# A change to a kernel

A Trainium2 kernel in raw Bass. Each change is traced through the code before it is run; then its result is given, and at the end why.

## The inputs

From the reference program:

~~~python
D_MODEL = 1024
BATCH = 1
SEQ = 256
DEPTH = 2
HEAD_DIM = 64
MIX_WIDTH = D_MODEL
MOBA_HEADS = 6
MLSTM_HEADS = 4
SWA_Q_HEADS = 6
SWA_KV_HEADS = 2
MOBA_WIDTH = MOBA_HEADS * HEAD_DIM
MLSTM_WIDTH = MLSTM_HEADS * HEAD_DIM
SWA_Q_WIDTH = SWA_Q_HEADS * HEAD_DIM
SWA_KV_WIDTH = SWA_KV_HEADS * HEAD_DIM
MOBA_BLOCK = 256
MOBA_TOPK = 3
MOBA_Q_CHUNK = 64
MLSTM_CHUNK = 64
CONV_WIDTH = 4
SWA_WINDOW = 128
ROPE_THETA = 10000.0
D_FF = 4 * D_MODEL
NORM_EPS = 1e-6
IN_SPLITS = (MOBA_WIDTH, MOBA_WIDTH, MOBA_WIDTH, SWA_Q_WIDTH, SWA_KV_WIDTH, SWA_KV_WIDTH, 2 * MLSTM_WIDTH, MLSTM_WIDTH, MLSTM_WIDTH, MLSTM_HEADS, MLSTM_HEADS)
IN_WIDTH = sum(IN_SPLITS)
RET_HEADS = D_MODEL // 128
RET_QK_DIM = 64
RET_V_DIM = 128
RET_QK = RET_HEADS * RET_QK_DIM
RET_V = RET_HEADS * RET_V_DIM
CHUNK = 128
ROPE_BASE = 10000.0
POOL_WINDOWS = (2, 4, 8, 16)
POOL_GROUPS = len(POOL_WINDOWS)
POOL_DIM = D_MODEL // 2
POOL_GROUP_DIM = POOL_DIM // POOL_GROUPS
N_BRANCH = 2
N_MOD = 6
def setup_inputs(seed=0):
    out = dict(first_inputs(seed))
    for name, value in second_inputs(seed + 1).items():
        if name != "x":
            out[name + "_2"] = value
    return out
def setup_inputs(seed=0):
    import zlib
    import numpy as np
    out = dict(_drawn_inputs(seed))
    spreads = {}
    factors = {'conv_b': 4.173,
     'igate_b': 35.783,
     'mlstm_norm': 4.624,
     'moba_q_norm': 8.0,
     'moba_k_norm': 8.0,
     'swa_q_norm': 8.0,
     'swa_k_norm': 8.0,
     'swa_sinks': 3.728,
     'b_ada_2': 8.0,
     'norm1_2': 8.0,
     'pool_scale_2': 6.306,
     'norm2_2': 8.0,
     'final_norm_2': 8.151}
    for name, (base, spread) in spreads.items():
        noise = np.random.default_rng([zlib.crc32(name.encode()), seed]).standard_normal(out[name].shape)
        drawn = base * np.exp(spread * noise) if base else spread * noise
        out[name] = __import__('jax').numpy.asarray(drawn.astype(out[name].dtype))
    for name, factor in factors.items():
        out[name] = (out[name] * factor).astype(out[name].dtype)
    return out
~~~

## The kernel

This version passes the check below. Parts that the changes do not touch are left out, as marked.

~~~python
from contextlib import ExitStack
import concourse.bass as bass
from concourse import mybir
F32 = mybir.dt.float32
F32R = mybir.dt.float32r
ACT = mybir.ActivationFunctionType
ALU = mybir.AluOpType
AX = mybir.AxisListType.X
ds = bass.ds
P = 128
D = 1024
S = 256
KT = D // P
LAYERS = 2
# ... lines 15 to 34 left out
MOD = 6 * KT
ADA_GROUP = 512
# ... lines 37 to 50 left out
ADA_UNITS = 4
ADA_PLAN = {
    ("A", 0): (0, 7, lambda q: 4 + q * 28 // 24 if q < 24 else 32 + (q - 24) * 25 // 32),
    ("A", 1): (7, 7, lambda q: 4 + q * 28 // 24 if q < 24 else 32 + (q - 24) * 25 // 32),
    ("P", 0): (14, 2, None),
    ("F", 0): (16, 4, lambda q: 5 + q * 52 // 32),
    ("P", 1): (20, 2, None),
    ("F", 1): (22, 2, lambda q: 6 + 2 * q),
}
P_LOADS = (3, 4, 5, 12, 13, 16, 18, 22)
def ada_loads(stage):
    g0, n, at = ADA_PLAN[stage]
    if stage[0] == "P":
        return [(p, g0 * ADA_UNITS + i) for i, p in enumerate(P_LOADS)]
    return [(NS + i if i < 3 else at(2 * i - 5) + 1 + NS, g0 * ADA_UNITS + i) for i in range(n * ADA_UNITS)]
def ada_tiles(stage):
    g0, n, at = ADA_PLAN[stage]
    beside = {}
    for q in range(8 * n):
        beside.setdefault(at(q), []).append(8 * g0 + q)
    return beside
# ... lines 72 to 77 stand in the diff
N_ACC = [sum(6 if v in TILE_NORMS else 3 for v in range(n)) for n in range(10)]
V_LN1, V_LN2, V_N1, V_N2, V_FIN, V_C, V_CONVB, V_PSC, V_CONVW = 0, 16, 32, 48, 64, 72, 80, 88, 96
V_BADA, V_MLN, V_HN = 128, 224, 228
VECS = 236
K_ID, K_ONE, K_BLK, K_COS, K_SIN = 0, 128, 256, 384, 640
K_MT, K_SEL, K_PAIR = 896, 1152, 1664
K_DEC, K_CNT = 896, 2944
NCON = 3008
N_MASK, N_DEC, NCONST = 1920, 2688, 4800
def shape_constants():
    import numpy as np
    f = np.float32
    c = np.zeros((P, NCONST), f)
    p = np.arange(P)
    t = np.arange(S)
    c[:, K_ID:K_ID + P] = np.eye(P, dtype=f)
# ... lines 94 to 115 left out
class Chain:
    def __init__(self, eng, sem, base):
        self.eng, self.sem, self.base, self.n = eng, sem, base, 0
    def done(self, ins):
        ins.then_inc(self.sem, 1)
        self.n += 1
        return self.n
    def wait(self, mark):
        self.eng.wait_ge(self.sem, self.base + mark)
    def link(self, ins):
        self.wait(self.done(ins))
def program(nc, consts, x, ln1, w_in, conv_w, conv_b, igate_b, fgate_b, mlstm_norm, moba_q_norm, moba_k_norm,
# ... lines 128 to 131 left out
    with ctx:
        def sb(name, shape, dt=F32, stack=ctx):
            return stack.enter_context(nc.sbuf_tensor(name, shape, dt))
        def sem(name):
            return ctx.enter_context(nc.semaphore(name))
# ... lines 137 to 147 left out
        with ExitStack() as beside_y:
            ada = sb("ada", [P, 3, 2, ADA_GROUP], F32, beside_y)
            ada_acc = sb("ada_acc", [P, 2, ADA_GROUP], F32, beside_y)
        y2 = sb("y2", [P, KT, 2, S], F32R)
        sqt = sb("sqt", [P, 2, 2, S])
        ssq = sb("ssq", [P, 2, S])
        rstd = sb("rstd", [P, W])
        var = sb("var", [P, S])
        rs_tmp = sb("rs_tmp", [P, S])
        rstd2 = sb("rstd2", [P, S])
        vecT = sb("vecT", [P, VECS])
        modT = sb("modT", [P, LAYERS * MOD])
        nx = sb("nx", [P, LAYERS, KT])
        nx2 = sb("nx2", [P, LAYERS, KT])
        gate_b = sb("gate_b", [4, 4])
        sinkrow = sb("sinkrow", [1, 12])
        sink = sb("sink", [P, 12])
# ... lines 165 to 171 stand in the diff
        with ExitStack() as mlp:
            u2 = sb("u2", [P, MLP_UP, 2, S], F32R, mlp)
            ru = sb("ru", [P, 2, 2 * S], F32, mlp)
        with ExitStack() as ffn:
            sb("under_gt", [P, 22 * 2 * S], F32, ffn)
            gt = sb("gt", [P, 2, W], F32, ffn)
            upv = sb("upv", [P, 2, W], F32, ffn)
        with ExitStack() as ends:
            xtok = sb("xtok", [P, 2, D], F32, ends)
            rows = sb("rows", [P, 2, P], F32, ends)
        with ExitStack() as last:
            sb("under_hf", [P, 22 * 2 * S + 4 * W], F32, last)
            hf = sb("hf", [P, KT, S], F32, last)
        with ExitStack() as mix_a:
            proj = sb("proj", [P, 22, S], F32, mix_a)
            with ExitStack() as first_steps:
# ... lines 188 to 233 left out
        ident = con[:, K_ID:K_ID + P]
# ... lines 235 to 239 left out
        vec = lambda at: vecT[:, at:at + 1]
        ln1_of = lambda l: lambda k: vec(V_LN1 + l * KT + k)
        ln2_of = lambda l: lambda k: vec(V_LN2 + l * KT + k)
        nx_of = lambda l: lambda k: nx[:, l, k:k + 1]
        nx2_of = lambda l: lambda k: nx2[:, l, k:k + 1]
        mod_of = lambda l, at, n=1: modT[:, l * MOD + at:l * MOD + at + n]
        acc = ctx.enter_context(nc.psum_tensor("acc", [P, 4, 512], F32))
        mx = ctx.enter_context(nc.psum_tensor("mx", [P, 4, 512], F32))
        halves = lambda bank: bank.rearrange("p (a t) -> p a t", a=2)
        landed = [sem(f"landed{j}") for j in range(NS)]
        zeroed = sem("zeroed")
        hi_ready = sem("hi_ready")
        lo_ready = sem("lo_ready")
        slab_used = sem("slab_used")
        bank_done = sem("bank_done")
        chunk_done = sem("chunk_done")
# ... lines 256 to 262 stand in the diff
        n_hi = sem("n_hi"); n_sq = sem("n_sq"); n_acc = sem("n_acc"); h_ready = sem("h_ready")
        n_ss = sem("n_ss"); n_var = sem("n_var"); n_ln = sem("n_ln"); n_rs = sem("n_rs")
        nx_ready = sem("nx_ready")
        chain_boot = sem("chain_boot")
        chain_n = sem("chain_n")
        chain_a = [sem(f"chain_a{l}") for l in range(LAYERS)]
        chain_b = [sem(f"chain_b{l}") for l in range(LAYERS)]
        chain_d = sem("chain_d")
        chain_ada = sem("chain_ada")
        u_small = sem("u_small"); d_small = sem("d_small"); u_pos = sem("u_pos"); u_relu = sem("u_relu"); u_sq = sem("u_sq"); u_hi_ready = sem("u_hi_ready"); u_ready = sem("u_ready")
        g_scaled = sem("g_scaled"); g_silu = sem("g_silu"); g_up = sem("g_up"); g_prod = sem("g_prod")
        g_hi = sem("g_hi"); g_ready = sem("g_ready")
        m_ready = sem("m_ready")
        v_t = sem("v_t"); v_sb = sem("v_sb")
        qk_sq = sem("qk_sq"); qk_ss = sem("qk_ss"); qk_r = sem("qk_r"); qk_ln = sem("qk_ln"); qk_s = sem("qk_s")
        qk_e = sem("qk_e"); qk_n = sem("qk_n"); qk_rot = [sem(f"qk_rot{n}") for n in range(2)]; qk_sin = sem("qk_sin"); qk_rope = sem("qk_rope")
        swp_sb = sem("swp_sb")
# ... lines 280 to 316 left out
        def _(sp):
# ... lines 318 to 325 left out
            def load_ada(e):
                g, part = divmod(e, ADA_UNITS)
                if e >= 3:
                    sp.wait_ge(ada_sum, e - 2)
# ... lines 330 to 332 left out
            def partner_rows(dst, src, done):
                for at in range(0, P, HD):
                    for a, b in ((at, at + HD // 2), (at + HD // 2, at)):
                        sp.dma_start(dst[a:a + HD // 2], src[b:b + HD // 2]).then_inc(done, 16)
# ... lines 337 to 343 left out
            for l in range(LAYERS):
                i = a0[l]
                e0 = l * A_PROJ
                pending = ada_loads(("A", l))
# ... lines 348 to 388 left out
            for l in range(LAYERS):
# ... lines 390 to 416 left out
                pending = ada_loads(("F", l))
# ... lines 418 to 453 left out
        def _(act):
# ... lines 455 to 461 left out
            def rsqrt_seed(r, x, ln_done, done, n):
                nc.scalar.activation(r, x, ACT.Ln).then_inc(ln_done, 1)
                act.wait_ge(ln_done, n + 1)
                nc.scalar.activation(r, r, ACT.Exp, scale=-0.5).then_inc(done, 1)
# ... lines 466 to 482 left out
            def norm_seed(v, width=S):
                act.wait_ge(n_var, v + 1)
# ... lines 485 to 501 left out
            for l in range(LAYERS):
# ... lines 503 to 518 left out
                def spread_exp():
                    act.wait_ge(f_uc, l + 1)
                    nc.scalar.activation(ebc[:], mx[:, 0], ACT.Copy).then_inc(f_bcsb, 1)
                    if l == 0:
                        act.wait_ge(s_con, 32)
                        act.wait_ge(s_mask, 16)
                        nc.scalar.activation(ident_r[:], ident, ACT.Copy)
                        nc.scalar.activation(masks[:], mask_raw[:], ACT.Copy).then_inc(m_ready, 1)
                def conv_silu():
                    act.wait_ge(cv_ready, l + 1)
                    if l == 0:
                        nc.scalar.activation(cact[:], vecT[:, V_C:V_C + KT], ACT.Silu).then_inc(c_silu, 1)
# ... lines 531 to 733 left out
            for l in range(LAYERS):
# ... lines 735 to 760 left out
                def gated_high(q):
                    act.wait_ge(b_gt, l * 4 + q + 1)
                    if q == 0:
                        act.wait_ge(ada_out, (16, 22)[l])
# ... lines 765 to 892 left out
        def _(dve):
# ... lines 894 to 901 left out
            def refine(c, r, x, t):
                c.link(V.tensor_tensor(t, r, r, ALU.mult))
                c.link(V.scalar_tensor_tensor(t, t, -0.5, x, ALU.mult, ALU.mult))
                c.link(V.scalar_tensor_tensor(r, t, 1.5, r, ALU.add, ALU.mult))
            cn = Chain(dve, chain_n, 0)
            def shift_columns(shift):
                both = shift.unsqueeze(2).to_broadcast([P, KT, 2])
                cn.link(V.tensor_copy(h_hi[:, :, S:], both))
# ... lines 910 to 919 left out
            def square_tile(v, k):
                dve.wait_ge(n_sq, N_SQ[v] + k + 1)
                if k >= 2:
                    if k >= 4:
                        dve.wait_ge(n_acc, N_ACC[v] + k - 3)
                    V.tensor_tensor(ssq[:, k % 2], ssq[:, k % 2], sqt[:, k % 2, 0], ALU.add).then_inc(n_acc, 1)
# ... lines 926 to 935 left out
            def norm_squares(v, b):
                dve.wait_ge(n_sq, N_SQ[v] + b + 1)
                if b:
                    if b > 1:
                        dve.wait_ge(n_acc, N_ACC[v] + b - 1)
                    V.tensor_tensor(ssq[:], ssq[:], sqt[:, b % 2], ALU.add).then_inc(n_acc, 1)
            def norm_var(v, width=S):
                dve.wait_ge(n_ss, v + 1)
                V.tensor_scalar(var[:, 0:width], mx[:, 0, 0:width], D * EPS, None, ALU.add).then_inc(n_var, 1)
            def norm_root(v, width=S):
                dve.wait_ge(n_rs, v + 1)
                refine(cn, rstd[:, 0:width], var[:, 0:width], rs_tmp[:, 0:width])
            def norm_rstd(v, width=S):
                norm_var(v, width)
                norm_root(v, width)
            ca = Chain(dve, chain_ada, 0)
# ... lines 952 to 966 stand in the diff
                        dve.wait_ge(ada_sum, e)
                    else:
                        ca.wait(ca.n)
                    ins = V.scalar_tensor_tensor(o, ada[:, e % 3, part], w, o, ALU.mult, ALU.add)
                if part:
# ... lines 972 to 989 stand in the diff
                                       ALU.add, ALU.mult).then_inc(nx_ready, 1)
            boot = Chain(dve, chain_boot, 0)
            boot.done(V.memset(head_eps[:], HD * EPS))
            boot.done(V.memset(mean_eps[:], EPS))
            boot.done(V.memset(rstd[:, S:], 1.0))
            def tokens_turned(b):
                dve.wait_ge(boot_t, b + 1 + (b >= 2))
                V.tensor_copy(xT[:, 2 * b:2 * b + 2].rearrange("p k t -> p (k t)"), mx[:, b]).then_inc(x_ready, 2 if b < 3 else 4)
# ... lines 998 to 1003 stand in the diff
                boot.done(V.tensor_scalar(vecT[:, V_MLN:VECS], acc[:, 3, V_MLN:VECS], float(HD) ** 0.5, None, ALU.mult))
                boot.link(V.tensor_copy(sink[:], acc[:, 3, 256:268]))
                boot.link(V.tensor_scalar(negsink[:], sink[:], -1.0, None, ALU.mult))
                dve.wait_ge(s_small, 48)
            tokens_turned(0)
            dve.wait_ge(boot_t, 3)
            V.tensor_scalar(vecT[:, 0:V_LN2], acc[:, 3, 256:256 + V_LN2], float(D) ** 0.5, None, ALU.mult).then_inc(vec_ready, 1)
            dve.wait_ge(vec_ready, 1)
            tokens_turned(2)
            tokens_turned(3)
            low_tile(0, 0, ln1_of(0))
            low_tile(0, 1, ln1_of(0))
            lo_upto(0)
            dve.wait_ge(x_second, 1)
            for k in range(2, KT):
                low_tile(0, k, ln1_of(0))
# ... lines 1020 to 1022 left out
            for l in range(LAYERS):
# ... lines 1024 to 1026 left out
                def gates_to_sbuf():
                    at = A_AT[C_GATES]
                    dve.wait_ge(slab_used, p0 + at + 1)
                    c.done(V.tensor_tensor(gi[:], acc[0:4, at % 3, 0:S], rstd[0:4, 0:S], ALU.mult))
                    V.tensor_tensor(gf[:], acc[32:36, at % 3, 0:S], rstd[32:36, 0:S], ALU.mult).then_inc(ap_ev, 1)
                    dve.wait_ge(ap_ev, e0 + at + 1)
                def gates_biased():
                    c.wait(c.n)
                    c.done(V.tensor_scalar(gi[:], gi[:], gate_b[:, l:l + 1], None, ALU.add))
                    c.link(V.tensor_scalar(gf[:], gf[:], gate_b[:, 2 + l:3 + l], None, ALU.add))
                    V.scalar_tensor_tensor(g_a[:], gf[:], -1.0, gf[:], ALU.mult, ALU.min).then_inc(f_abs, 1)
                    dve.wait_ge(f_abs, l + 1)
                def gate_maxima():
                    dve.wait_ge(f_ln, l + 1)
                    c.link(V.scalar_tensor_tensor(gf[:], gf[:], 0.0, g_a[:], ALU.min, ALU.subtract))
                    c.link(V.tensor_tensor_scan(g_F[:], ones4[:], gf[:], 0.0, ALU.mult, ALU.add))
                    c.link(V.tensor_tensor(g_u[:], gi[:], g_F[:], ALU.subtract))
                    V.tensor_tensor_scan(g_M[:], ones4[:], g_u[:], 0.0, ALU.mult, ALU.max).then_inc(f_M, 1)
                    dve.wait_ge(f_M, l + 1)
                    V.tensor_tensor(g_G[:], g_F[:], g_M[:], ALU.add).then_inc(f_G, 1)
# ... lines 1047 to 1058 left out
                def convolve(j):
                    for k in range(4):
# ... lines 1061 to 1065 left out
                        ins = V.scalar_tensor_tensor(cv[:, k, j:], src[:, 0:S - j], vec(V_CONVW + l * 16 + (3 - j) * 4 + k), cv[:, k, j:],
                                                     ALU.mult, ALU.add)
                        if j < 3 or k < 3:
                            marks[k] = c.done(ins)
# ... lines 1070 to 1075 left out
                def head_norm(g):
                    dve.wait_ge(qk_s, l * 5 + g + 1)
                    r = rr[:, g % 2]
                    c.link(V.scalar_tensor_tensor(seed2[:], seed2[:], -0.5, rv[:, g % 2], ALU.mult, ALU.mult))
                    c.link(V.scalar_tensor_tensor(r, seed2[:], 1.5, r, ALU.add, ALU.mult))
# ... lines 1081 to 1085 left out
                def rope(g):
# ... lines 1087 to 1090 left out
                    c.link(V.tensor_tensor(pair, pair, cos2, ALU.mult))
                    dve.wait_ge(qk_sin, l * 5 + g + 1)
                    V.tensor_tensor(pair, pair, r3, ALU.add).then_inc(qk_rope, 1)
                    dve.wait_ge(qk_rope, l * 5 + g + 1)
                def arguments(h):
# ... lines 1096 to 1101 left out
                    V.scalar_tensor_tensor(marg[:, i, 0:S], mbc[:, h], nucol[:, h:h + 1], con[:, K_MT:K_MT + S],
                                           ALU.add, ALU.add)
                    V.scalar_tensor_tensor(marg[:, i, S:384], mbc[:, h, P:S], nucol[:, 4 + h:5 + h], con[:, K_MT:K_MT + P],
                                           ALU.add, ALU.add).then_inc(ml_arg, 1)
# ... lines 1106 to 1118 left out
                def ml_bounded():
                    dve.wait_ge(ml_d, l + 1)
                    dve.wait_ge(f_bcsb, l * 3 + 3)
                    c.link(V.tensor_tensor(m_d, m_d, ebc[:], ALU.max))
                def ml_variance():
                    dve.wait_ge(ml_ss, l + 1)
                    V.scalar_tensor_tensor(m_v, m_d, HD * EPS, mx[:, 0], ALU.mult, ALU.add).then_inc(ml_v, 1)
# ... lines 1126 to 1138 left out
                def maxima(j):
# ... lines 1140 to 1142 left out
                    c.link(V.tensor_reduce(st_mx[:, i], mx[:, 0:2, 0:384].rearrange("p n (b k) -> p n b k", b=3), AX, ALU.max))
                    c.link(V.tensor_tensor(st_mx[:, i, :, 1:2], st_mx[:, i, :, 1:2], st_mx[:, i, :, 2:3], ALU.max))
# ... lines 1145 to 1152 left out
                def probabilities(j):
                    i = j % 2
                    dve.wait_ge(at_e, l * 6 + j + 1)
                    if PAIRS[j] >= 3:
                        c.link(V.tensor_tensor(st_den[:, i], st_den[:, i], st_es[:, i], ALU.add))
                    c.link(V.reciprocal(st_rec[:, i], st_den[:, i]))
# ... lines 1159 to 1169 left out
                def residual(b):
# ... lines 1171 to 1175 left out
                    V.tensor_tensor(pair, acc[:, b].rearrange("p (c t) -> p c t", c=2), pair, ALU.add).then_inc(x_ready, 2)
                    dve.wait_ge(x_ready, 8 * (l * 2 + 1) + 2 * b + 2)
                c.done(V.memset(ones4[:], 1.0))
# ... lines 1179 to 1297 left out
                c.link(V.tensor_tensor(rstd2[:], rstd[:, 0:S], rstd[:, 0:S], ALU.mult))
# ... lines 1299 to 1302 left out
                ada_beside = beside(("A", l))
                for j in range(MLP_UP // 2):
# ... lines 1305 to 1310 left out
                    V.tensor_tensor(ru[:, j % 2].rearrange("p (c t) -> p c t", c=2), acc[:, b:b + 2, 0:S], sqt[:, 0],
                                    ALU.add).then_inc(u_pos, 1)
# ... lines 1313 to 1324 left out
                for d in range(32):
# ... lines 1326 to 1332 left out
                    if s == 3:
# ... lines 1334 to 1338 left out
                        c.link(V.tensor_tensor(t, mx[:, 1 + n % 3, 0:S], sqt[:, n % 2, 1], ALU.add))
                        c.link(V.tensor_tensor(t, t, rstd2[:], ALU.mult))
                        V.tensor_tensor(xT[:, n], t, xT[:, n], ALU.add).then_inc(x_ready, 1)
# ... lines 1342 to 1346 left out
            for l in range(LAYERS):
# ... lines 1348 to 1354 left out
                def rope2(g):
# ... lines 1356 to 1359 left out
                    c.link(V.tensor_tensor(pair, pair, cos2, ALU.mult))
                    dve.wait_ge(b_sin, l * 4 + g + 1)
                    V.tensor_tensor(pair, pair, r3, ALU.add).then_inc(b_rope, 1)
# ... lines 1363 to 1372 left out
                def gated(q):
# ... lines 1374 to 1376 left out
                    c.link(V.scalar_tensor_tensor(b_tmp[:], b_tmp[:], -0.5, bv[:], ALU.mult, ALU.mult))
                    c.link(V.scalar_tensor_tensor(rb[:], b_tmp[:], 1.5, rb[:], ALU.add, ALU.mult))
                    c.link(V.tensor_tensor(rb[:], mx[:, 2], rb[:], ALU.mult))
# ... lines 1380 to 1386 left out
                def pooled(g):
                    dve.wait_ge(bp_sh, e0 + B_PIN + g + 1)
                    src = projb[:, B_PIN + g, 0:S]
                    c.link(V.tensor_copy(pad[:, 0, 16:], src))
                    for n in range(g + 1):
                        a, b = n % 2, 1 - n % 2
                        step = 1 << n
                        c.link(V.tensor_tensor(pad[:, b, 16:], pad[:, a, 16:], pad[:, a, 16 - step:16 + S - step], ALU.add))
                    sums = pad[:, (g + 1) % 2, 16:]
                    cnt = con[:, K_CNT + 16 * g:K_CNT + 16 * (g + 1)]
                    c.done(V.tensor_tensor(few[:], sums[:, 0:16], cnt, ALU.mult))
                    c.link(V.scalar_tensor_tensor(src[:, 16:], sums[:, 16:], 1.0 / (2 << g), src[:, 16:], ALU.mult, ALU.subtract))
                    V.tensor_tensor(src[:, 0:16], few[:], src[:, 0:16], ALU.subtract).then_inc(b_pool, 1)
                    dve.wait_ge(b_pool, l * 4 + g + 1)
                def pool_scaled(g):
# ... lines 1402 to 1404 left out
                    c.link(V.tensor_scalar(h_hi[:, g, 0:S], mx[:, g, 0:S], psc, None, ALU.mult))
# ... lines 1406 to 1413 left out
                def pool_merged(j):
# ... lines 1415 to 1420 left out
                    V.tensor_tensor(ap2, ap2, ar2, ALU.add).then_inc(b_ap, 1)
# ... lines 1422 to 1428 left out
                def norm_gain2():
                    dve.wait_ge(ada_out, (16, 22)[l])
                    V.scalar_tensor_tensor(nx2[:, l], mod_of(l, 4 * KT, KT), 1.0, vecT[:, V_N2 + l * KT:V_N2 + (l + 1) * KT],
                                           ALU.add, ALU.mult).then_inc(nx_ready, 1)
                    dve.wait_ge(nx_ready, (2, 4)[l])
                def residual2(j):
                    dve.wait_ge(slab_used, b_out0[l] + j + 1)
                    V.scalar_tensor_tensor(xT[:, j], acc[:, j % 4, 0:S], mod_of(l, 2 * KT + j), xT[:, j],
                                           ALU.mult, ALU.add).then_inc(x_ready, 1)
                    dve.wait_ge(x_ready, 8 * v + j + 1)
                g0 = ADA_PLAN["P", l][0]
                lo_upto(p0 + 2)
                c.done(V.memset(pad[:], 0.0))
# ... lines 1442 to 1445 left out
                ada_product(8 * g0 + 0)
                to_sbuf(0, 1, 2)
                ada_product(8 * g0 + 1)
                ada_product(8 * g0 + 2)
                lo_upto(p0 + 8)
                ada_product(8 * g0 + 3)
                lo_upto(p0 + 9)
                to_sbuf(3, 4)
                lo_upto(p0 + 10)
                ada_product(8 * g0 + 4)
                to_sbuf(5, 6)
                rope2(0)
                lo_upto(p0 + 11)
                to_sbuf(7)
                ada_product(8 * g0 + 5)
                ada_product(8 * g0 + 6)
# ... lines 1462 to 1467 stand in the diff
                rope2(2)
                to_sbuf(11, 12)
                ada_product(8 * g0 + 8)
                to_sbuf(13)
                ada_product(8 * g0 + 9)
                lo_upto(p0 + 18)
# ... lines 1474 to 1480 stand in the diff
                ada_product(8 * g0 + 11)
                to_sbuf(17)
                decayed(0)
                lo_upto(p0 + 22)
                ada_product(8 * g0 + 12)
                lo_upto(p0 + 24)
                to_sbuf(18, 19)
                lo_upto(p0 + 27)
                to_sbuf(20)
                ada_product(8 * g0 + 13)
                to_sbuf(21)
# ... lines 1492 to 1500 stand in the diff
                decayed(2)
                decayed(3)
                lo_upto(p0 + 31)
                to_sbuf(26)
                pooled(0)
                to_sbuf(27)
                pooled(1)
                lo_upto(p0 + 32)
                to_sbuf(28)
                gated(0)
                lo_upto(p0 + 34)
                to_sbuf(29)
                gated_low(0)
                to_sbuf(30)
                pooled(2)
                lo_upto(p0 + 35)
# ... lines 1517 to 1601 left out
                ada_beside = beside(("F", l))
                for u in range(22):
# ... lines 1604 to 1614 left out
                    V.scalar_tensor_tensor(up[:, 0:S], up[:, 0:S], up[:, S:S + 1], gate[:, 0:S], ALU.add, ALU.mult).then_inc(g_prod, 1)
# ... lines 1616 to 1622 left out
                if l == 0:
                    dve.wait_ge(ada_out, 16)
# ... lines 1625 to 1627 left out
                for d in range(22):
# ... lines 1629 to 1635 left out
                    if d == FFO_END[n]:
# ... lines 1637 to 1644 left out
                        c.link(V.scalar_tensor_tensor(xT[:, n], mx[:, 1 + n % 3, S:], gate, xT[:, n], ALU.mult, ALU.add))
                        V.scalar_tensor_tensor(xT[:, n], mx[:, 1 + n % 3, 0:S], gate, xT[:, n], ALU.mult, ALU.add).then_inc(x_ready, 1)
# ... lines 1647 to 1658 left out
        def _(pe):
            mm = nc.tensor.matmul
            def slab(i, rhs, outp, before=None):
                pe.wait_ge(lo_ready, i + 1)
                for k in range(KT):
                    if before:
                        before(k)
                    mm(outp, w_hi[:, i % NS, k], rhs[:, k, 0], start=k == 0, stop=False)
                    mm(outp, w_hi[:, i % NS, k], rhs[:, k, 1], start=False, stop=False)
                    ins = mm(outp, w_lo[:, i % NS, k], rhs[:, k, 0], start=False, stop=k == KT - 1)
                return ins
            def slab_pool(i, outp, n):
                cols = lambda w, k: w[:, i % NS].rearrange("p k n -> p (k n)")[:, k * 256 + n * P:k * 256 + (n + 1) * P]
                pe.wait_ge(lo_ready, i + 1)
                for k in range(4):
                    mm(outp, cols(w_hi, k), h_hi[:, k, 0:S], start=k == 0, stop=False)
                    mm(outp, cols(w_hi, k), h_lo[:, k, 0:S], start=False, stop=False)
                    ins = mm(outp, cols(w_lo, k), h_hi[:, k, 0:S], start=False, stop=k == 3)
                return ins
            def both(bank, i, j, part, first, last):
                mm(halves(bank), w_hi[:, i % NS, j], part, start=first, stop=False)
                return mm(bank[:, S:], w_lo[:, i % NS, j], part[:, 0], start=False, stop=last)
            def slab_both(i, rhs, bank, before=None, first=True, last=True):
                pe.wait_ge(lo_ready, i + 1)
                for k in range(KT):
                    if before:
                        before(k)
                    ins = both(bank, i, k, rhs(k), first and k == 0, last and k == KT - 1)
                return ins
            def row_chunk(i, n, hi, lo, first, last):
                o = acc[:, n // 2, n % 2 * S:(n % 2 + 1) * S]
                mm(o, w_hi[:, i % NS, n], hi, start=first and n % 2 == 0, stop=False)
                mm(o, w_hi[:, i % NS, n], lo, start=False, stop=False)
                return mm(o, w_lo[:, i % NS, n], hi, start=False, stop=last and n % 2 == 1)
            def norm_sum(v):
                pe.wait_ge(n_acc, N_ACC[v + 1])
                if ADA_DONE[v]:
# ... lines 1696 to 1707 stand in the diff
                for _ in range(n):
                    mm(acc[:, 2, S:], ident, con[:, 0:K_BLK], start=True, stop=True)
            pe.wait_ge(s_con, 16)
            keep_going(3)
            for b in range(4):
                if b % 2 == 0:
                    pe.wait_ge(s_x[b // 2], 16)
                for k in range(2):
                    for t in range(2):
                        kt = 2 * b + k
                        ins = nc.tensor.transpose(mx[:, b, (2 * k + t) * P:(2 * k + t + 1) * P],
                                                  xtok[:, t, kt * P:(kt + 1) * P], ident)
                ins.then_inc(boot_t, 1)
                if b == 1:
                    pe.wait_ge(s_ln1, 16)
                    nc.tensor.transpose(acc[:, 3, 256:256 + V_LN2], rows[0:V_LN2, 0], con[0:V_LN2, K_ID:K_ID + V_LN2]).then_inc(boot_t, 1)
            keep_going(4)
            def rest_of_vectors():
                pe.wait_ge(s_rows, 8 * 16)
                pe.wait_ge(vec_ready, 1)
                nc.tensor.transpose(acc[:, 3, 0:P], rows[:, 0], ident)
# ... lines 1729 to 1731 left out
                mm(acc[:, 3, 256:268], one[0:1, :], sinkrow[:], start=True, stop=True).then_inc(boot_t, 1)
            for l in range(LAYERS):
                p0, o0, m0 = a0[l], a_out[l], a_mlp[l]
                e0 = l * A_PROJ
                def project(*ix):
                    for i in ix:
                        if i >= 3:
                            pe.wait_ge(ap_ev, e0 + i - 2)
                        slab(p0 + i, h2[:, :, :, 0:S], acc[:, i % 3, 0:S],
                             before=(lambda k: pe.wait_ge(h_ready, l * 16 + k + 1)) if i == 0 else
                             (lambda k: norm_sum(l * 2) if k == (4 if l else 7) else None) if i == 1 else None).then_inc(slab_used, 1)
                def gate_rows(n):
                    pe.wait_ge(s_con, 32)
                    pe.wait_ge(f_M, l + 1)
                    for i in range(2):
                        h = 2 * n + i
                        ins = mm(mx[:, 1 + n, i * S:(i + 1) * S], con[0:4, K_SEL + h * P:K_SEL + (h + 1) * P], g_M[:],
                                 start=True, stop=True)
                    ins.then_inc(f_bc, 1)
                def gate_columns():
                    pe.wait_ge(s_con, 32)
                    pe.wait_ge(f_M, l + 1)
                    for t in range(2):
                        mm(mx[:, 3, 4 * t:4 * t + 4], g_u[:, t * P:(t + 1) * P], con[0:4, K_ID:K_ID + 4], start=True, stop=True)
                    pe.wait_ge(f_E2, l + 1)
                    for n in range(2):
                        ins = mm(mx[:, 0, n * S:(n + 1) * S], con[0:4, K_PAIR + n * P:K_PAIR + (n + 1) * P], g_E[:],
                                 start=True, stop=True)
                    ins.then_inc(f_uc, 1)
                def values(b):
                    pe.wait_ge(ap_ev, e0 + A_AT[V_PAIRS[b][1]] + 1)
                    for n, ch in enumerate(V_PAIRS[b]):
                        for t in range(2):
                            o = slice((2 * n + t) * P, (2 * n + t + 1) * P)
                            ins = nc.tensor.transpose(acc[:, 3, o] if b else mx[:, 2, o],
                                                      proj[:, A_PLACE[ch], t * P:(t + 1) * P], ident)
                    ins.then_inc(v_t, 1)
                def sums(g):
# ... lines 1770 to 1772 left out
                    mm(acc[:, 3], blk, sqq[:], start=True, stop=True).then_inc(qk_ss, 1)
                def ml_scores(k):
                    if k == 0:
                        pe.wait_ge(cv_silu, l + 1)
                    for a, t, n in ((0, 0, S), (S, P, P)):
                        for i in range(2):
                            b = i * HD
                            ins = mm(mx[:, i, a:a + n], cv[b:b + HD, 2 + k, t:t + P], cv[b:b + HD, k, t:t + n], start=True, stop=True)
                    ins.then_inc(ml_s, 1)
                def ml_outputs(k):
# ... lines 1783 to 1785 left out
                    for bank in (2, 3):
                        for t, (a, n) in enumerate(((0, S), (S, P))):
                            for i in range(2):
                                b = i * HD
                                lhs = vtok[:, 0, 2 * k + t, b:b + HD] if bank == 2 else one[:, 0:HD]
                                ins = mm(mx[b:b + HD, bank, k * S + t * P:(k + 1) * S], lhs, m_w[k][:, i, a:a + n],
                                         start=t == 0, stop=t == 1)
                    ins.then_inc(ml_nd, 2)
                def at_scores(j):
# ... lines 1795 to 1801 left out
                    for i in range(2):
                        if p < 3:
                            mm(mx[:, i, 0:384].rearrange("p (b k) -> p b k", b=3)[:, 0:3:2], ident_r[:],
                               masks[:, 0:P].unsqueeze(1).to_broadcast([P, 2, P]), start=True, stop=False)
                        else:
                            mm(mx[:, i, 0:384], ident_r[:], masks[:, 384:768], start=True, stop=False)
                    for a, t, k0, k1 in ((0, 0, 0, P), (P, P, 0, P), (2 * P, P, P, S)) if p < 3 else ((0, 0, 0, P), (P, P, 0, S)):
                        for i in range(2):
# ... lines 1810 to 1815 left out
                            ins = mm(mx[:, i, a:a + k1 - k0], q[:, t:t + P], key[:, k0:k1], start=False, stop=k1 == S)
                    ins.then_inc(at_s, 1)
                def turn(j):
                    pe.wait_ge(at_p, l * 6 + j + 1)
                    for i in range(2):
                        for a in (0, P, 2 * P):
                            ins = nc.tensor.transpose(mx[:, 2 + i, a:a + P], pr[j % 2][:, i, a:a + P], ident)
                    ins.then_inc(at_t, 1)
                def at_outputs(j):
# ... lines 1825 to 1835 left out
                    for bank, t, a, first, last in ((2, 0, 0, True, True), (3, 0, P, True, False), (3, 1, 2 * P, False, True)):
                        for i in range(2):
                            ins = mm(mx[i * HD:(i + 1) * HD, bank, 384:512], v(i, t), pT[:, i, a:a + P], start=first, stop=last)
                    ins.then_inc(at_o, 1)
                def ml_sums():
                    pe.wait_ge(ml_sq, l + 1)
                    mm(mx[:, 0], blk, m_sq, start=True, stop=True).then_inc(ml_ss, 1)
# ... lines 1843 to 1873 left out
                project(0, 1, 2)
                if l == 0:
                    rest_of_vectors()
                project(3, 4, 5, 6, 7, 8)
                gate_rows(0)
                project(9)
                sums(0)
                gate_columns()
                project(10)
                gate_rows(1)
                project(11, 12)
# ... lines 1885 to 1888 left out
                project(13, 14)
# ... lines 1890 to 1892 left out
                sums(1)
# ... lines 1894 to 1899 left out
                project(15, 16)
                pe.wait_ge(ml_p, l * 4 + 3)
                ml_sums()
                project(17)
                pe.wait_ge(v_sb, l * 3 + 2)
                sums(2)
# ... lines 1906 to 1908 left out
                project(18, 19, 20)
# ... lines 1910 to 1912 left out
                sums(3)
                project(21, 22)
# ... lines 1915 to 1921 left out
                sums(4)
# ... lines 1923 to 1966 left out
                turn(5)
                out_bank(6, 1)
                at_outputs(5)
                out_bank(6, 0)
                out_bank(6, 2)
                out_bank(7, 0)
                out_bank(7, 1)
                out_bank(4, 3)
                out_bank(7, 2)
                out_bank(5, 3)
                out_bank(6, 3)
                out_bank(7, 3)
                up_part(0, 0, 6)
                up_part(1, 0, 6)
                up_part(0, 6, 8)
                up_part(1, 6, 8)
# ... lines 1983 to 1992 stand in the diff
                        up_slab(k)
                    ada_after(k)
                for d in range(32):
                    n, s = divmod(d, 4)
                    if n >= 3 and s == 0:
                        pe.wait_ge(x_ready, 8 * (l * 2 + 2) + n - 2)
                    slab_both(m0 + MLP_UP + d, lambda k: u2[:, 8 * s + k], mx[:, 1 + n % 3], first=s == 0, last=s == 3,
                              before=(lambda k: pe.wait_ge(u_ready, l * 16 + 4 * s + k // 2 + 1)) if n == 0 else None,
                              ).then_inc(slab_used, 1)
                    ada_after(MLP_UP + d)
            def to_tokens(k):
                pe.wait_ge(fin_h, k + 1)
                for t in range(2):
                    ins = nc.tensor.transpose(acc[:, 2 * t + k // 4, k % 4 * P:(k % 4 + 1) * P], hf[:, k, t * P:(t + 1) * P], ident)
                    if k == 7:
                        ins.then_inc(fin_t, 1)
            for l in range(LAYERS):
                p0, f0 = b0[l], b_ffn[l]
                e0 = l * B_PROJ
                def project(*chunks):
                    for i in chunks:
                        if i >= 4:
                            pe.wait_ge(bp_ev, e0 + i - 3)
                        slab(p0 + i, h2, acc[:, i % 4, 0:W],
                             before=(lambda k: pe.wait_ge(h_ready, l * 16 + 32 + k + 1)) if i == 0 else
                             (lambda k: norm_sum(l * 2 + 4) if k == 4 else None) if i == 1 else None).then_inc(slab_used, 1)
                def values2(g):
                    pe.wait_ge(bp_sh, e0 + B_V + 2 * g + 2)
                    for n in range(2):
                        for t in range(2):
                            ins = nc.tensor.transpose(mx[:, 2 + g % 2, (2 * n + t) * P:(2 * n + t + 1) * P],
                                                      projb[:, B_V + 2 * g + n, t * P:(t + 1) * P], ident)
                    ins.then_inc(b_vt, 1)
                def ret_scores(q):
# ... lines 2027 to 2029 left out
                    for a, t, n in ((0, 0, S), (S, P, P)):
                        for i in range(2):
                            b = i * HD
                            ins = mm(mx[:, i, a:a + n], projb[b:b + HD, B_K + q, t:t + P], projb[b:b + HD, B_Q + q, t:t + n],
# ... lines 2034 to 2036 left out
                def ret_outputs(q):
                    pe.wait_ge(b_vsb, l * 4 + q + 1)
                    for i in range(2):
                        h = 2 * q + i
                        pe.wait_ge(b_p, l * 8 + h + 1)
                        for t, (a, n) in enumerate(((0, S), (S, P))):
                            ins = mm(mx[:, 2, i * S + t * P:(i + 1) * S], vtokb[:, h // 2, 2 * (h % 2) + t], pb[:, i, a:a + n],
                                     start=t == 0, stop=t == 1)
                    ins.then_inc(b_ret, 1)
                def grouped(g):
                    pe.wait_ge(b_pool, l * 4 + g + 1)
                    mm(mx[:, g, 0:S], wgrp[:, l * 4 + g], projb[:, B_PIN + g, 0:S], start=True, stop=True).then_inc(b_grp, 1)
                def ret_sums(q):
                    pe.wait_ge(b_sq, l * 4 + q + 1)
                    mm(mx[:, 3], one, sqb[:], start=True, stop=True).then_inc(b_ss, 1)
# ... lines 2052 to 2070 left out
                        ins = slab_pool(b_pool0[l] + j, acc[:, j, n * S:(n + 1) * S], n)
                    ins.then_inc(slab_used, 1)
                def out_part(j, k0, k1):
                    i, o = b_out0[l] + j, acc[:, j, 0:S]
                    if k0 == 0:
                        bank_free(B_RET + B_POOL + j)
                        pe.wait_ge(lo_ready, i + 1)
                    for k in range(k0, k1):
                        if j == 0:
                            pe.wait_ge(b_mrg, l * 4 + k // 2 + 1)
                        mm(o, w_hi[:, i % NS, k], y_hi[:, k], start=k == 0, stop=False)
                        mm(o, w_hi[:, i % NS, k], y_lo[:, k], start=False, stop=False)
                        ins = mm(o, w_lo[:, i % NS, k], y_hi[:, k], start=False, stop=k == KT - 1)
                    if k1 == KT:
                        ins.then_inc(slab_used, 1)
                def out_slab(j):
# ... lines 2087 to 2099 stand in the diff
                pe.wait_ge(b_vsb, l * 4 + 1)
# ... lines 2101 to 2107 stand in the diff
                pe.wait_ge(ada_out, g0 + 2)
                ret_scores(1)
                project(26)
                pe.wait_ge(b_vsb, l * 4 + 2)
                ret_sums(0)
                ret_scores(2)
                project(27, 28, 29, 30)
                pe.wait_ge(b_gt, l * 4 + 1)
                ret_outputs(1)
                project(31)
                pe.wait_ge(b_r, l * 4 + 1)
                ret_sums(1)
                project(32, 33, 34)
                pe.wait_ge(b_r, l * 4 + 2)
                values2(3)
                ret_scores(3)
                pe.wait_ge(b_gt, l * 4 + 2)
                ret_outputs(2)
                project(35)
                pe.wait_ge(b_vsb, l * 4 + 4)
                ret_sums(2)
                project(36)
                pe.wait_ge(b_p, l * 8 + 7)
                grouped(0)
                project(37, 38)
# ... lines 2133 to 2136 left out
                project(39)
                pe.wait_ge(b_r, l * 4 + 3)
                ret_sums(3)
                project(40, 41, 42, 43)
# ... lines 2141 to 2147 left out
                ret_slab(3)
                ret_slab(4)
                ret_slab(5)
                ret_slab(6)
                ret_slab(7)
                pool_slab(0)
                pool_slab(1)
                pool_slab(2)
                pool_slab(3)
                out_part(0, 0, 6)
                out_part(1, 0, 6)
                out_part(0, 6, 8)
                out_part(1, 6, 8)
                out_slab(2)
                out_slab(3)
                out_slab(4)
# ... lines 2164 to 2173 stand in the diff
                    else:
                        pe.wait_ge(x_ready, 8 * (l * 2 + 5) + s + 5)
                    slab(f0 + s, h2, acc[:, s % 4, 0:W],
                         before=(lambda t: pe.wait_ge(h_ready, l * 16 + 40 + t + 1)) if s == 0 else
                         (lambda t: norm_sum(l * 2 + 5) if t == 4 else None) if s == 1 else None).then_inc(slab_used, 1)
                    if s == 3:
                        pe.wait_ge(n_var, l * 2 + 6)
                    ada_after(s)
                ends = 0
                for d in range(22):
                    i = f0 + FFN_IN + d
                    pe.wait_ge(lo_ready, i + 1)
                    for at, n, k0, count in ffo_runs(d):
                        if n >= 3 and k0 == 0:
                            pe.wait_ge(x_ready, 8 * (l * 2 + 6) + n - 2)
                        for k in range(k0, k0 + count):
# ... lines 2190 to 2196 left out
                    if l == 1 and d >= 2 and d - 2 in FFO_END:
                        to_tokens(FFO_END.index(d - 2))
            to_tokens(7)
            pe.wait_ge(n_acc, N_ACC[9])
            for t in range(2):
                for n in range(2):
                    ins = mm(mx[:, 0, t:t + 1], ssq[:, n, t * P:(t + 1) * P], one[:, 0:1], start=n == 0, stop=n == 1)
# ... lines 2204 to 2221 left out
~~~

## The check

Each version is built for the chip and then run in the instruction-level simulator with its race detector on. The run must end, and the outputs must be finite and agree with the reference within bounds. A version can fail by a data race, a semaphore race, a deadlock, NaN or inf, wrong values, a read of memory that it has not written, or a refusal by the build. The simulator fills memory that was never written with NaN and refuses most reads of bytes that still belong to an earlier tile.

## Change 1, to the kernel above

~~~diff
--- before.py
+++ after.py
@@ -72,6 +72,10 @@
 def ada_sums_at(stage, later):
     g0, n, at = ADA_PLAN[stage]
     return {at(8 * i + 7) + later: g0 + i for i in range(n)}
+ADA_STAGES = (("A", 0), ("A", 1), ("P", 0), ("F", 0), ("P", 1), ("F", 1))
+def ada_end(stage, later):
+    g0, n, at = ADA_PLAN[stage]
+    return at(8 * n - 1) + later
 ADA_DONE = (0, 0, 7, 7, 14, 16, 20, 22, 24)
 TILE_NORMS = (2, 4, 5, 6, 7, 8)
 N_SQ = [sum(8 if v in TILE_NORMS else 4 for v in range(n)) for n in range(10)]
@@ -165,7 +169,8 @@
         negsink = sb("negsink", [P, 12])
         cact = sb("cact", [P, KT])
         head_eps = sb("head_eps", [P, 1])
-        ada_part = sb("ada_part", [P, 4])
+        ada_fold = sb("ada_fold", [P, 32])
+        ada_rows = sb("ada_rows", [P, 7, 4, 4])
         few = sb("few", [P, 16])
         mean_eps = sb("mean_eps", [P, 1])
         wgrp = sb("wgrp", [P, LAYERS * 4, P])
@@ -256,7 +261,7 @@
         x_ready = sem("x_ready")
         ap_ev = sem("ap_ev"); bp_ev = sem("bp_ev"); bp_sh = sem("bp_sh")
         ada_landed = [sem(f"ada_landed{j}") for j in range(3)]
-        ada_sum = sem("ada_sum"); ada_col = sem("ada_col"); ada_out = sem("ada_out")
+        ada_sum = sem("ada_sum"); ada_row = sem("ada_row"); ada_col = sem("ada_col"); ada_out = sem("ada_out")
         s_con = sem("s_con"); s_con2 = sem("s_con2"); s_x = [sem(f"s_x{n}") for n in range(2)]
         s_ln1 = sem("s_ln1"); x_second = sem("x_second"); s_mask = sem("s_mask"); s_rows = sem("s_rows"); s_rows2 = sem("s_rows2"); s_small = sem("s_small"); s_grp = sem("s_grp")
         boot_t = sem("boot_t"); c_silu = sem("c_silu"); vec_ready = sem("vec_ready")
@@ -952,15 +957,15 @@
             def ada_product(q):
                 e, part = divmod(q, 2)
                 g, k = divmod(q, 8)
-                o = ada_acc[:, g % 2]
+                o = ada_acc[:, 0]
                 if q == 0:
                     dve.wait_ge(c_silu, 1)
                 if part == 0:
                     dve.wait_ge(ada_landed[e % 3], 16 * (e // 3) + 16)
                 w = cact[:, k:k + 1]
                 if k == 0:
-                    if g >= 2:
-                        dve.wait_ge(ada_col, g - 1)
+                    if g >= 1:
+                        dve.wait_ge(ada_row, g)
                     ins = V.tensor_scalar(o, ada[:, e % 3, 0], w, None, ALU.mult)
                 else:
                     if part == 0:
@@ -972,18 +977,25 @@
                     ins.then_inc(ada_sum, 1)
                 else:
                     ca.done(ins)
-            def ada_columns(g):
-                dve.wait_ge(ada_col, g + 1)
-                ca.link(V.tensor_reduce(ada_part[:], mx[:, 0].rearrange("p (n k) -> p n k", n=4), AX, ALU.add))
-                V.tensor_tensor(modT[:, 4 * g:4 * g + 4], ada_part[:], vecT[:, V_BADA + 4 * g:V_BADA + 4 * g + 4],
-                                ALU.add).then_inc(ada_out, 1)
+            def ada_turned(stage, g):
+                dve.wait_ge(ada_sum, ADA_UNITS * (g + 1))
+                ca.link(V.transpose(ada_acc[:, 1], ada_acc[:, 0]))
+                V.tensor_reduce(ada_rows[:, g - ADA_PLAN[stage][0]].rearrange("p n m -> p (n m)"),
+                                ada_acc[:, 1].rearrange("p (b k) -> p b k", b=16), AX, ALU.add).then_inc(ada_row, 1)
+            def ada_columns(stage):
+                g, n, at = ADA_PLAN[stage]
+                dve.wait_ge(ada_col, ADA_STAGES.index(stage) + 1)
+                V.tensor_tensor(modT[:, 4 * g:4 * (g + n)], mx[:, 0, 0:4 * n], vecT[:, V_BADA + 4 * g:V_BADA + 4 * (g + n)],
+                                ALU.add).then_inc(ada_out, n)
             def beside(stage):
-                tiles, columns = ada_tiles(stage), ada_sums_at(stage, 6)
+                tiles = ada_tiles(stage)
                 def work(p):
                     for q in tiles.get(p, ()):
                         ada_product(q)
-                    if p in columns:
-                        ada_columns(columns[p])
+                        if q % 8 == 7:
+                            ada_turned(stage, q // 8)
+                    if p == ada_end(stage, 6):
+                        ada_columns(stage)
                 return work
             def norm_gain(l):
                 V.scalar_tensor_tensor(nx[:, l], mod_of(l, KT, KT), 1.0, vecT[:, V_N1 + l * KT:V_N1 + (l + 1) * KT],
@@ -998,6 +1010,7 @@
                 dve.wait_ge(x_ready, (2, 0, 4, 8)[b])
             def rest_of_vectors():
                 dve.wait_ge(boot_t, 6)
+                boot.done(V.tensor_reduce(ada_fold[:], ident.rearrange("p (a k) -> p k a", a=4), AX, ALU.add))
                 boot.done(V.tensor_scalar(vecT[:, V_LN2:V_C], acc[:, 3, V_LN2:V_C], float(D) ** 0.5, None, ALU.mult))
                 V.tensor_copy(vecT[:, V_C:P], acc[:, 3, V_C:P]).then_inc(vec_ready, 1)
                 boot.done(V.tensor_copy(vecT[:, P:V_MLN], acc[:, 3, P:V_MLN]))
@@ -1462,6 +1475,7 @@
                 lo_upto(p0 + 14)
                 ada_product(8 * g0 + 7)
                 to_sbuf(8, 9)
+                ada_turned(("P", l), g0)
                 lo_upto(p0 + 15)
                 to_sbuf(10)
                 rope2(1)
@@ -1474,7 +1488,6 @@
                 to_sbuf(14)
                 ada_product(8 * g0 + 10)
                 lo_upto(p0 + 20)
-                ada_columns(g0 + 0)
                 rope2(3)
                 to_sbuf(15, 16)
                 lo_upto(p0 + 21)
@@ -1492,9 +1505,10 @@
                 ada_product(8 * g0 + 14)
                 ada_product(8 * g0 + 15)
                 to_sbuf(22)
+                ada_turned(("P", l), g0 + 1)
                 decayed(1)
                 to_sbuf(23)
-                ada_columns(g0 + 1)
+                ada_columns(("P", l))
                 to_sbuf(24)
                 lo_upto(p0 + 29)
                 to_sbuf(25)
@@ -1696,12 +1710,11 @@
                     pe.wait_ge(ada_out, ADA_DONE[v])
                 mm(mx[:, 0, 0:S], one, ssq[:, 0], start=True, stop=False)
                 mm(mx[:, 0, 0:S], one, ssq[:, 1], start=False, stop=True).then_inc(n_ss, 1)
-            def ada_sums(g):
-                pe.wait_ge(ada_sum, ADA_UNITS * (g + 1))
-                if g >= 1:
-                    pe.wait_ge(ada_out, g)
-                for n in range(4):
-                    ins = nc.tensor.transpose(mx[:, 0, n * P:(n + 1) * P], ada_acc[:, g % 2, n * P:(n + 1) * P], ident)
+            def ada_sums(stage):
+                g, n, at = ADA_PLAN[stage]
+                pe.wait_ge(ada_row, g + n)
+                for m in range(4):
+                    ins = mm(mx[32 * m:32 * (m + 1), 0, 0:4 * n], ada_fold[:], ada_rows[:, 0:n, :, m], start=True, stop=True)
                 ins.then_inc(ada_col, 1)
             h_part = lambda k: h2[:, k, :, 0:S]
             def keep_going(n):
@@ -1983,10 +1996,9 @@
                 norm_sum(l * 2 + 1)
                 up_slab(2)
                 up_slab(3)
-                sums = ada_sums_at(("A", l), 4)
                 def ada_after(p):
-                    if p in sums:
-                        ada_sums(sums[p])
+                    if p == ada_end(("A", l), 4):
+                        ada_sums(("A", l))
                 pe.wait_ge(n_var, l * 2 + 2)
                 for k in range(MLP_UP):
                     if k >= 4:
@@ -2087,13 +2099,10 @@
                     bank_free(B_RET + B_POOL + j)
                     slab(b_out0[l] + j, y2, acc[:, j % 4, 0:S]).then_inc(slab_used, 1)
                 g0 = ADA_PLAN["P", l][0]
-                project(0, 1, 2, 3, 4, 5, 6, 7, 8, 9, 10, 11, 12)
-                pe.wait_ge(n_var, l * 2 + 5)
-                ada_sums(g0 + 0)
-                project(13, 14, 15, 16)
+                project(0, 1, 2, 3, 4, 5, 6, 7, 8, 9, 10, 11, 12, 13, 14, 15, 16)
                 values2(0)
                 project(17, 18)
-                pe.wait_ge(ada_out, g0 + 1)
+                pe.wait_ge(n_var, l * 2 + 5)
                 ret_scores(0)
                 values2(1)
                 project(19, 20, 21)
@@ -2101,7 +2110,7 @@
                 values2(2)
                 project(22, 23, 24)
                 pe.wait_ge(b_p, l * 8 + 1)
-                ada_sums(g0 + 1)
+                ada_sums(("P", l))
                 project(25)
                 pe.wait_ge(b_vsb, l * 4 + 3)
                 ret_outputs(0)
@@ -2164,10 +2173,9 @@
                 out_slab(5)
                 out_slab(6)
                 out_slab(7)
-                sums = ada_sums_at(("F", l), 4)
                 def ada_after(p):
-                    if p in sums:
-                        ada_sums(sums[p])
+                    if p == ada_end(("F", l), 4):
+                        ada_sums(("F", l))
                 for s in range(FFN_IN):
                     if s >= 4:
                         pe.wait_ge(g_up if s % 2 else g_scaled, l * 22 + s // 2 - 1)
~~~

### Trace

1. The diff, hunk by hunk.
- Helpers: adds `ADA_STAGES` and `ada_end`.
- SBUF: `ada_part` [P,4] goes; `ada_fold` [P,32] and `ada_rows` [P,7,4,4] come.
- Semaphores: adds `ada_row`.
- `ada_product`: always accumulates in `ada_acc[:, 0]`; its first tile waits on `ada_row`.
- DVE: new `ada_turned` (block transpose into `ada_acc[:, 1]`, reduce into `ada_rows`); `ada_columns` runs once a stage and adds n to `ada_out`; `beside` follows.
- Boot: a reduce makes `ada_fold`, on `chain_boot`.
- B layer, DVE: two `ada_turned` calls and one `ada_columns`.
- PE: `ada_sums(stage)` is four matmuls into `mx` bank 0; A, F and P call sites move; an `ada_out` wait gives way to `n_var`.

2. Is the arithmetic right? A Vector transpose turns each 32×32 block in place (the Trainium skill, VectorE). So `ada_acc[32a+i, 1, 32b+k]` holds the sum at partition 32a+k, column 32b+i. The reduce over k, with `b=16`, gives [P,16]. As b = 4n+m, its column is 128n+32m+i, which fits `ada_rows[:, slot, n, m]`. `ada_fold` sums the identity over `a` in `p (a k) -> p k a`, so it is 1 where p mod 32 equals k. Matmul m then puts the sum over a into partition 32m+i, column 4·slot+n. `modT[:, 4g+4·slot+n]` wants exactly element 128·(4(g+slot)+n)+32m+i. The values agree.

3. Are the operands legal? `mm(mx[32 * m:32 * (m + 1), 0, 0:4 * n], ada_fold[:], ada_rows[:, 0:n, :, m], ...)` has K=128, M=32 and 28 columns at most. Output starts 0, 32, 64 and 96 are column tiles, and the whole output lies in one bank. Each `start=True` clears bits in its own quadrant only (the Trainium skill, PSUM). All operands are fp32. The moving operand is [P,n,4] against an output of [32,4n]: element counts match, and strides 16 and 4 with inner count 4 form one even walk. No printed line settles whether the builder also compares ranks. In `ada_columns` one input is PSUM and one SBUF, both 4n wide. Transpose operands are both [128,512], multiples of 32. Legal on what is shown.

4. Is `ada_fold` written before its read? `boot.done(V.tensor_reduce(ada_fold[:], ident...` follows `dve.wait_ge(boot_t, 6)`; PE raised `boot_t` after `s_con`, so `ident` is there. The later `boot.link(V.tensor_copy(sink...` waits for the full `chain_boot` count, this reduce included. DVE raises `ada_row` only later, and PE waits for it. Ordered. The added increment moves `sink` and `negsink` up by one on `chain_boot`; any wait by another engine on a fixed late count would be in omitted lines. The printed waits compute from `self.n`.

5. Is `ada_acc` safe with one accumulator? Group 0: products 0..7 bring `ada_sum` to 4. `ada_turned` waits `ADA_UNITS * (g + 1)` = 4, transposes, and `ca.link` waits for it before the reduce. Group 1's first product does `dve.wait_ge(ada_row, g)` = 1, after that reduce. This covers the overwrite of both halves, since transpose 1 comes later still. Group 13: `ada_sum` 56, first product waits `ada_row` 13. Group 23: 96 and 23. Could a first product wait for a reduce not yet issued? In `beside`, `if q % 8 == 7` runs directly after tile 7. In P, `ada_turned(("P", l), g0)` follows product 7 and precedes product 8; the second follows product 15. No cycle.

6. `ada_rows` slots: stage A0 uses 0..6, `ada_row` reaches 7, PE waits g+n = 7. A1 reuses slot 0: DVE has by then passed `dve.wait_ge(ada_col, 1)`, raised by the last A0 matmul. Values for the six stages: `ada_row` 7, 14, 16, 20, 22, 24 and `ada_col` 1 to 6. `ADA_STAGES` stands in execution order. Each read and reuse is covered.

7. Does `ada_out` by n satisfy its readers? It takes 7, 14, 16, 20, 22, 24. `ADA_DONE` holds 7, 7, 14, 16, 20, 22, 24; PE's `g0 + 2` is 16 or 22; `(16, 22)[l]` fits. The mid-stage `g0 + 1` wait is removed. Layer 1 of B needs columns 48..63, groups 12 to 15, complete at 16; `nx2` of layer 1 needs groups 20 and 21, complete at 22. An increment above 1 already occurs on compute instructions, as `then_inc(x_ready, 2 if b < 3 else 4)` shows.

8. Do the late positions exist? A: at(55) = 32 + 775//32 = 56, so PE at 60, DVE at 62. The old last group had these same positions. F0: at(31) = 55, giving 59 and 61, again the old last ones. F1: at(15) = 36, giving 40 and 42. `ada_end` is never called for P, whose `at` is None.

9. Bank 0 of `mx` in A and F: before the A loop stands `pe.wait_ge(n_var, l * 2 + 2)`, and in F `n_var` at s == 3, so the norm value has been read. The down products use banks 1..3. The next `norm_sum` waits for the stage's `ada_out`, so DVE's column read is over. No collision.

10. Bank 0 in P: was the removed `ada_out` wait needed by `ret_scores(0)`? No first-half sum is in the bank any more; the last occupant is `norm_sum(l * 2 + 4)`, read by `norm_var`, and `pe.wait_ge(n_var, l * 2 + 5)` now stands just before it. `values2(0)` writes bank 2, now ahead of that wait; earlier readers of that bank precede `x_ready` and hence the `n_acc` count PE met in `norm_sum`. Then `pe.wait_ge(b_p, l * 8 + 1)` covers head 0 in bank 0 before `ada_sums`, and `ada_out, g0 + 2` covers the column read before `ret_scores(1)`.

11. Does P deadlock? DVE reaches `ada_columns` after `to_sbuf(23)`. PE must have finished project 24, which needs `bp_ev` e0+21, given by `to_sbuf(20)`, already issued. Head 0 comes from `decayed(0)`, also earlier; `ada_row` g0+2 comes after `to_sbuf(22)`, which needs only project 22. PE proceeds and raises `ada_col`. No cycle.

12. `ada` and `ada_acc` fill 16 KiB under `y2`. In each B layer ACT's first write there waits `ada_out` 16 or 22, and that increment follows `ada_col`, hence PE's `ada_row` wait, hence every reduce. The half `ada_acc[:, 1]` is therefore free at that write. The tensors' own sizes grow by 560 bytes a partition; the total cannot be formed from the printed lines.

13. No fault was found. The riskiest new access is the matmul group overwriting `mx` bank 0 in P among the retention scores, closed by `pe.wait_ge(b_p, l * 8 + 1)` before and `pe.wait_ge(ada_out, g0 + 2)` after. What remains open is the rank of the matmul's moving operand and any omitted fixed wait on `chain_boot`. The forecast is a pass.

Verdict before the run: it passes the check (chance of passing: 82 in 100).

### Result

The version passed the check. It also gave the right result on a Trainium2 chip.

## Why change 1 passed

A near version deadlocked:

~~~text
DeadlockException: Deadlock detected!
simulate(): machine quiescent with 20 timeline(s) still parked — deadlock:
  core 0 I-1283: parked on SemWait { wait: SyncWait { sync_type: semaphore, id: 111, ant_name: Some("slab_used"), wait_mode: sem_ge_imm, wait_value: Some(92), wait_reg: None }, receive_overhead_ns: 35 }
  core 0 I-1711: parked on SemWait { wait: SyncWait { sync_type: semaphore, id: 158, ant_name: Some("u_pos"), wait_mode: sem_ge_imm, wait_value: Some(8), wait_reg: None }, receive_overhead_ns: 8 }
[cut]
~~~

From that version to this one:

~~~diff
--- before.py
+++ after.py
@@ -989,10 +989,10 @@
                                 ALU.add).then_inc(ada_out, n)
             def beside(stage):
-                tiles, sums = ada_tiles(stage), ada_sums_at(stage, 2)
+                tiles = ada_tiles(stage)
                 def work(p):
                     for q in tiles.get(p, ()):
                         ada_product(q)
-                    if p in sums:
-                        ada_turned(stage, sums[p])
+                        if q % 8 == 7:
+                            ada_turned(stage, q // 8)
                     if p == ada_end(stage, 6):
                         ada_columns(stage)
~~~

The change keeps one accumulator, `o = ada_acc[:, 0]`, and a group's first tile waits until the previous group is transposed and reduced: `dve.wait_ge(ada_row, g)`. DVE itself issues the reduce that raises `ada_row`, so on this in-order queue the reduce must precede that wait. `if q % 8 == 7:` with `ada_turned(stage, q // 8)` places it directly after the eighth tile, before the next group's tile 0.

The near version placed it at `at(8 * i + 7) + 2`. In stage ("A", 0), `at(7)` is 4 + 196 // 24 = 12, so group 0 was turned at 14, while `at(8)` is 4 + 224 // 24 = 13. DVE waited at 13 for `ada_row` 1, which only its own position 14 could raise.

The message shows waits for `u_pos` 8 and `slab_used` 92 and names no `ada_row` wait before the cut. A stall at position 13 fits: likely seven pairs had been issued, and the eighth `u_pos` never came. The rest are likely followers. In F, `at(8)` is 18 and 22, equal to the late turn positions; tiles run first there, so those stages would stall too (not run).

The rule comes from the code. In P the explicit order, `ada_turned(("P", l), g0)` before `ada_product(8 * g0 + 8)`, does the same.

The trace in hindsight. Step 5 decided it: it asked whether a first product could wait for a reduce not yet issued, and closed that with `if q % 8 == 7` running directly after tile 7.

Step 12 overclaims with "hence every reduce": `ada_out` 16 in layer 0 covers groups 0 to 15, and 22 in layer 1 covers groups 0 to 21, out of 24. Step 9's closing claim that the next `norm_sum` waits for the stage's `ada_out` does not hold for ("F", 1): no printed `norm_sum` follows that stage, and the final sum into `mx` bank 0 stands behind `pe.wait_ge(n_acc, N_ACC[9])`, so there the order would rest on DVE raising that `n_acc` after its column read.

Step 4 rested partly on left-out lines: the DVE call of `rest_of_vectors` and any fixed `chain_boot` wait. Step 10's bank 2 order and step 12's overlay of `y2` also lean on unprinted lines. The pass settles, for this build, the open doubts about the moving operand's rank and about `chain_boot`, as well as the unformed space total.

To carry over. When a double buffer is cut to one and the same queue both waits for its release and issues that release, compute the position of each release and of the next group's first use, and check that the release comes earlier in program order.
